# A change to a kernel

A Trainium2 kernel in raw Bass for eight cores. Each change is traced through the code before it is run; then its result is given, and at the end why.

## The inputs

From the reference program:

~~~python
D_MODEL = 1024
BATCH = 1
SEQ = 512
DEPTH = 1
MEM_LEN = 256
EPS = 1e-6
M_HEADS = 4
M_INNER = 2 * D_MODEL
M_HD = M_INNER // M_HEADS
M_CONV = 4
M_CHUNK = 128
A_HEADS = 8
A_QK = D_MODEL // 16
A_V = 2 * A_QK
A_WIDTH = A_HEADS * A_V
Q_BLOCK = 128
X_HEADS = 4
X_HD = D_MODEL // X_HEADS
X_WIDTH = X_HEADS * X_HD
REL_BUCKETS = 32
REL_MAX_DIST = 128
D_FF = 2816
N_BRANCH = 3
IN_SIZES = [M_INNER, M_INNER, M_HEADS, M_HEADS,
            A_HEADS * 2 * A_QK, A_HEADS * 2 * A_QK, A_WIDTH,
            X_WIDTH, N_BRANCH * D_MODEL]
IN_WIDTH = sum(IN_SIZES)
IN_SPLITS = [int(s) for s in np.cumsum(IN_SIZES)[:-1]]
kernel_name = 'hybrid_mlstm_diffattn_xattn_block'
~~~

The reference program's inputs, by name, type and shape, before any split over the cores:

~~~text
x: float32 [1, 512, 1024]
mem: float32 [1, 256, 1024]
positions: int32 [512]
rel_bias: float32 [32, 8]
ffn1_norm: float32 [1, 1024]
ffn1_w_gu: float32 [1, 1024, 5632]
ffn1_w_down: float32 [1, 2816, 1024]
mix_norm: float32 [1, 1024]
mem_norm: float32 [1, 1024]
w_in: float32 [1, 1024, 11272]
b_if: float32 [1, 8]
b_gate: float32 [1, 3072]
m_conv_w: float32 [1, 4, 2048]
m_conv_b: float32 [1, 2048]
m_wq: float32 [1, 4, 512, 512]
m_wk: float32 [1, 4, 512, 512]
m_wv: float32 [1, 4, 512, 512]
m_head_norm: float32 [1, 2048]
a_lam_q1: float32 [1, 64]
a_lam_k1: float32 [1, 64]
a_lam_q2: float32 [1, 64]
a_lam_k2: float32 [1, 64]
a_head_norm: float32 [1, 1024]
w_mem_kv: float32 [1, 1024, 2048]
w_branch_m: float32 [1, 2048, 1024]
w_branch_a: float32 [1, 1024, 1024]
w_branch_x: float32 [1, 1024, 1024]
w_out: float32 [1, 1024, 1024]
ffn2_norm: float32 [1, 1024]
ffn2_w_gu: float32 [1, 1024, 5632]
ffn2_w_down: float32 [1, 2816, 1024]
final_norm: float32 [1024]
~~~

## The kernel

This version passes the check below. Parts that the changes do not touch are left out, as marked.

~~~python
from contextlib import ExitStack
import numpy as np
import concourse.bass as bass
from concourse import mybir
F32 = mybir.dt.float32
F32R = mybir.dt.float32r
BF16 = mybir.dt.bfloat16
I32 = mybir.dt.int32
ALU = mybir.AluOpType
ACT = mybir.ActivationFunctionType
AX = mybir.AxisListType
CORES = 8
P = 128
S = 512
Q = S // CORES
OWN = slice(S - Q, S)
D = 1024
KD = D // P
# ... lines 19 to 21 left out
COLS = 256
# ... lines 23 to 26 left out
M_HEADS = 4
M_INNER = 2 * D
M_HD = M_INNER // M_HEADS
MK = M_HD // P
XM = M_HEADS * MK
# ... lines 32 to 34 left out
X_HD = D // X_HEADS
# ... lines 36 to 38 left out
A_SCALE = A_QK ** -0.5
X_SCALE = X_HD ** -0.5
HIDE = -1e30
KEYS4 = S // 4
QSTEP = 16
BSTEPS = Q // QSTEP
HALF = D // 2
C_XM, C_O, C_IF = 0, M_INNER, 2 * M_INNER
C_QA = C_IF + 2 * M_HEADS
C_KA, C_VA, C_QX, C_G = C_QA + D, C_QA + 2 * D, C_QA + 3 * D, C_QA + 4 * D
F_ROW = 32
GU = F // COLS
PARTS = ((0, 4), (4, 8), (8, GU))
LAST = len(PARTS) - 1
MEM_UNITS = (5, 6, 8, 9)
# ... lines 54 to 60 stand in the diff
    if h + 1 < M_HEADS:
        return ("xm", 2 * (h + 1)), ("xm", 2 * (h + 1) + 1)
    return (("ka", 0), ("ka", 1)) if h + 1 == M_HEADS else (("ka", 2), ("ka", 3))
def next_fill(h):
    return fill_blocks(h + 1)[0] if h + 1 < M_HEADS else ("ka", 2)
def fill_shape(name):
    return name, f"w_{name[0]}", name[1], KD, COLS, True
def side_blocks(h):
    if h == QA_HEAD:
        return [(("qa", c), "w_qa", c, 2, D, False) for c in range(4)]
    return [(("g", GATE[h], c), "w_g", 4 * GATE[h] + c, 2, D, False) for c in range(4)]
def weight_blocks():
    order = []
    def split(name, tensor, index, kts=KD, cols=COLS):
# ... lines 75 to 80 stand in the diff
            split(("up1", i), "gu1", GU + i)
            if i + 1 < GU:
                split(("gate1", i + 1), "gu1", i + 1)
        for c in range(4):
            split(("down1", p, c), f"down1_{p}", c, 2 * (hi - lo))
    split(("if", 0), "w_if", 0, KD, P)
    order.append(fill_shape(("xm", 0)))
    for c in range(4):
        plain(("qx", c), "w_qx", c, 2, D)
    order.append(fill_shape(("xm", 1)))
    for h in range(X_HEADS):
        plain(("xk", h), "w_xk", h, 2, D)
    for h in range(M_HEADS):
        if h:
            plain(("wv", h - 1), "wv", h - 1, MK, M_HD)
        f0, f1 = fill_blocks(h)
        order.append(fill_shape(f0))
# ... lines 98 to 123 stand in the diff
    for i in range(GU + 2):
        if i < GU:
            for kh in range(2):
                plain(("gu2", i, kh), "gu2", 2 * i + kh, 4, 2 * COLS)
        if i >= 2:
            plain(("down2", i - 2), "down2", i - 2, 2, D)
    return order
BLOCKS = weight_blocks()
NUMBER = {b[0]: n for n, b in enumerate(BLOCKS)}
SPLIT = [n for n, b in enumerate(BLOCKS) if b[5]]
SPLIT_NO = {n: i for i, n in enumerate(SPLIT)}
HALVED = [b[0] for b in BLOCKS if b[0][0] in ("down1", "xm", "ka")]
HALF_NO = {name: i for i, name in enumerate(HALVED)}
def hi_slots():
    held = [-1] * HI_SLOTS
    out = []
    for i, n in enumerate(SPLIT):
        later = i - SPLIT_NO[NUMBER[("if", 0)]] - 1
        slot = (later % HI_SLOTS) if later < 0 else later % HI_LATER
        out.append((slot, held[slot]))
        held[slot] = n
    return out
# ... lines 146 to 152 stand in the diff
    held = [-1 if gate is None else NUMBER[gate] for _, gate in SLOTS]
    loads = [0] * len(SLOTS)
    out = []
    for n in range(len(BLOCKS)):
        slot = min((s for s in range(len(SLOTS)) if held[s] < n), key=lambda s: held[s])
        loads[slot] += 1 if n else 0
        out.append((slot, loads[slot], held[slot]))
        held[slot] = n
    return out
RING = ring()
TURNS = ["qx"] + [f"x{_h}" for _h in range(X_HEADS)]
for _h in range(M_HEADS):
    TURNS += [f"q{_h}"] + ([f"y{_h - 1}"] if _h else []) + [f"k{_h}"] + ([] if _h else ["yx"]) + (["qa"] if _h == QA_HEAD else []) + [f"p{_h}"]
TURNS += [f"y{M_HEADS - 1}"]
TURN = {n: i for i, n in enumerate(TURNS)}
ROWS = [n for n in TURNS if n[0] != "y" or n == "yx"]
ROW = {n: i for i, n in enumerate(ROWS)}
# ... lines 170 to 181 left out
def build_in(nc, t, ctx):
# ... lines 183 to 185 left out
    def at(name, kb, shape, dtype=F32):
        return nc.alloc_sbuf_tensor_at(name, shape, dtype, offset=base + int(kb * KB))
# ... lines 188 to 204 left out
    smalls = at("smalls", 116.5, [P, 64])
# ... lines 206 to 226 left out
    xo = at("xo", 200, [P, HALF])
    h_own = at("h_own", 202, [P, KD, Q])
    mem_tok = at("mem_tok", 120, [P, MT, D])
# ... lines 230 to 233 left out
    g_sig = at("g_sig", 0, [P, 3, HALF])
    ym = at("ym", 6, [P, XM, Q])
    q_x = at("q_x", 10, [P, KD, Q])
    yx = at("yx", 12, [P, KD, Q])
# ... lines 238 to 255 left out
    tok = [at(f"tok{i}", 96 + 2 * i, [P, HALF]) for i in range(2)]
    q_f = at("q_f", 100, [P, MK, Q])
    qk_f = at("qk_f", 101, [P, MK, Q])
    s_w = at("s_w", 102, [P, NT, Q])
    s_row = at("s_row", 110.5, [P, COLS])
    pv_f = at("pv_f", 103, [P, MK, Q])
    qa_bd = at("qa_bd", 104, [P, A_HEADS, P])
    o_f = at("o_f", 108, [P, COLS])
    y_t = at("y_t", 109, [P, COLS])
    junk = at("junk", 110, [P, COLS], BF16)
    ka = [at(f"ka{i}", 48 + 2 * i, [P, S]) for i in range(A_HEADS)]
    x_tok = at("x_tok", 64, [P, NT, D])
    bias_sb = [at(f"bias_sb{i}", 80 + 2 * i, [P, S]) for i in range(4)]
# ... lines 269 to 279 stand in the diff
    act2 = [at(f"act2_{i}", 110.5 + 0.5 * i, [P, P]) for i in range(2)]
    fin_gain = at("fin_gain", 14, [P, HALF])
    y_out = at("y_out", 0, [P, HALF])
    w_raw = [at(f"w_raw{i}", kb, [P, 2048]) for i, (kb, _) in enumerate(SLOTS)]
    w_lo = [at(f"w_lo{i}", kb, [P, 2048], F32R) for i, (kb, _) in enumerate(SLOTS)]
    w_hi = [at(f"w_hi{i}", 176 + 8 * i, [P, 2048], F32R) for i in range(HI_SLOTS)]
    ident = cst[:, C_IDENT:C_IDENT + P]
    ident_r = at("ident_r", 207, [P, P], F32R)
    fold = cst[:, C_FOLD:C_FOLD + P]
    stack = cst[:, C_FOLD:C_FOLD + Q]
    mask = cst[:, C_MASK:C_MASK + Q]
    bias_dram = nc.dram_tensor("bias_dram", [A_HEADS * 4, Q, KEYS4], F32, kind="Internal").ap()
    pair = [ctx.enter_context(nc.psum_tensor(f"pair{i}", [P, 2, S], F32)) for i in range(4)]
    def bank(b):
        return pair[b // 2][:, b % 2, :]
# ... lines 295 to 305 left out
    hi_made, lo_made, block_done, half_done = sem("hi_made"), sem("lo_made"), sem("block_done"), sem("half_done")
# ... lines 307 to 330 left out
    tok_made, y_tok_made, tok_turned, fm_made = sem("tok_made"), sem("y_tok_made"), sem("tok_turned"), sem("fm_made")
    xm_made, tap_made, conv_made, silu_made = sem("xm_made"), sem("tap_made"), sem("conv_made"), sem("silu_made")
    o_made, bg_loaded, g_added, g_sig_made = sem("o_made"), sem("bg_loaded"), sem("g_added"), sem("g_sig_made")
# ... lines 334 to 344 left out
    bm_used, bx_used = sem("bm_used"), sem("bx_used")
# ... lines 346 to 352 left out
    def done(engine, name):
        engine.wait_ge(block_done, NUMBER[name] + 1)
    def tile_done(engine, name, j):
        if j == 0:
            engine.wait_ge(half_done, HALF_NO[name] + 1)
        else:
            done(engine, name)
    @block.sync
    def _(sp):
# ... lines 362 to 368 left out
        for n, (name, tensor, index, kts, cols, _) in enumerate(BLOCKS):
# ... lines 370 to 374 left out
            sp.dma_start(w_raw[slot][:, 0:kts * cols].rearrange("p (k c) -> p k c", c=cols), t[tensor][index])\
# ... lines 376 to 378 left out
        for half in range(2):
# ... lines 380 to 383 left out
    def _(pool):
# ... lines 385 to 401 left out
        for half in range(2):
            pool.dma_start(g_sig[half_rows(half), :, :].rearrange("q b c -> q (b c)"),
                           t["b_gate"][half:half + 1, :].to_broadcast([Q, 3 * HALF])).then_inc(bg_loaded, 16)
        done(pool, ("xv", 3))
# ... lines 406 to 415 left out
        for half in range(2):
            pool.dma_start(fin_gain[half_rows(half), :], t["fin_gain"][half:half + 1, :].to_broadcast([Q, HALF]))\
# ... lines 418 to 421 left out
    def _(act):
        a = nc.scalar
        chain = [0]
        def link(ins):
            chain[0] += 1
            ins.then_inc(chain_a, 1)
            act.wait_ge(chain_a, chain[0])
        def hi(n):
# ... lines 430 to 438 left out
        def ahead(name):
            hi(SPLIT[SPLIT_NO[NUMBER[name]] + AHEAD])
        def hi_of(name):
            hi(NUMBER[name])
        def ln_table():
            link(a.activation(smalls[:, 49:50], eps_c[:, 0:1], ACT.Ln))
        def rsqrt_mean(count, out, ln, src, n):
            ln_table()
            act.wait_ge(norm_summed, count)
            link(a.activation(ln, src, ACT.Ln, bias=eps_c[:, 0:1], scale=1.0 / n))
            a.activation(out, ln, ACT.Exp, scale=-0.5).then_inc(root_made, 1)
        act.wait_ge(consts_made, 3)
        a.activation(smalls[:, 48:49], eps_c[:, 0:1], ACT.Square)
        act.wait_ge(gains_loaded, 16)
        def x_hi(k):
# ... lines 454 to 456 left out
            a.activation(h_hl[:, 0, k, :], xT[:, k, :], ACT.Copy, scale=pcol("ffn1_norm", k)).then_inc(x_hi_made, 1)
# ... lines 458 to 466 left out
        hi(1)
        for g in range(4):
            a.activation(sq[:, 2 * g:2 * g + 2, :], xT[:, 2 * g:2 * g + 2, :], ACT.Square).then_inc(sq_made, 1)
        rsqrt_mean(ROOT["ffn1"], rinv[:, :], lnv[:, :], bank(4), D)
# ... lines 471 to 475 left out
        def mem_rows(n):
            act.wait_ge(mem_turned, n + 1)
            a.activation(mem_tok[:, n // 2, n % 2 * HALF:(n % 2 + 1) * HALF], bank(6), ACT.Copy).then_inc(mem_tok_made, 1)
# ... lines 479 to 483 left out
        for p, (lo, hi_) in enumerate(PARTS):
            for i in range(lo, hi_):
# ... lines 486 to 491 left out
                a.activation(act_hl[:, 0, 2 * (i - lo):2 * (i - lo) + 2, :], act_f[:, :, :], ACT.Copy)\
                    .then_inc(act_hi_made, 1)
                if i == 1:
                    act.wait_ge(mem_loaded, 16)
                    a.activation(mem_sq[:, :, :], mem_f[:, :, :], ACT.Square).then_inc(mem_sq_made, 1)
                if i == 2:
                    rsqrt_mean(ROOT["mem"], mem_rinv, lnv[:, 0:MEM], bank(5)[:, 0:MEM], D)
                if i in MEM_UNITS:
                    mem_rows(MEM_UNITS.index(i))
# ... lines 501 to 504 left out
            for m in range(KD):
                if m % 2 == 0:
                    ahead(("down1", p, m // 2))
                if p == LAST:
                    act.wait_ge(x_added, p * KD + m + 1)
                    a.activation(h_hl[:, 0, m, :], xT[:, m, :], ACT.Copy, scale=pcol("mix_norm", m)).then_inc(h_hi_made, 1)
                    if m >= 3:
                        act.wait_ge(mix_sq_added, m - 2)
                    a.activation(sqb[m % 2][:, :] if m else sq_sum[:, :], xT[:, m, :], ACT.Square)\
                        .then_inc(mix_sq_made, 1)
        act.wait_ge(bias_stored, 64 * BSTEPS)
        rsqrt_mean(ROOT["mix"], mix_rinv[:, :], lnv[:, :], bank(2), D)
        act.wait_ge(xo_turned, 1)
        a.activation(xo[:, :], bank(6), ACT.Copy).then_inc(xo_made, 1)
        def rows(name, src):
            i = ROW[name]
            if i >= 2:
                act.wait_ge(tok_turned, TURN[ROWS[i - 2]] + 1)
            a.activation(tok[i % 2][:, 0:src.shape[1]], src, ACT.Copy).then_inc(tok_made, 1)
        def tap3(x):
            h, e = divmod(x, MK)
            act.wait_ge(xm_made, x + 1)
            a.activation(xc[h % 2][:, e, :], xm_f[h % 2][:, e, 3:3 + S], ACT.Identity, bias=pcol("m_conv_b", x),
                         scale=pcol("m_conv_w", 16 * 3 + x)).then_inc(tap_made, 1)
# ... lines 529 to 543 left out
        link(a.activation(g_a[:, :], g_a[:, :], ACT.Exp, scale=-1.0))
# ... lines 545 to 547 left out
        done(act, ("qx", 3))
# ... lines 549 to 554 left out
        for h in range(2):
            done(act, ("xk", h))
# ... lines 557 to 559 left out
        for h in range(2, X_HEADS):
            done(act, ("xk", h))
# ... lines 562 to 565 left out
        silu(3)
        def x_exps():
            act.wait_ge(x_max, 1)
            for p in range(2):
                ins = a.activation(p_x[:, p, :], bank(3)[:, p * MEM:(p + 1) * MEM], ACT.Exp,
                                   bias=smalls[:, 18 + p:19 + p], scale=X_SCALE, accum_out=smalls[:, 20 + p:21 + p])
            ins.then_inc(x_exp, 1)
        def x_turns():
            act.wait_ge(x_turned, 1)
            a.activation(x_T[:, :, :, :].rearrange("p a b c -> p (a b c)"), bank(3), ACT.Copy).then_inc(x_T_made, 1)
        def pm_copy(n):
            act.wait_ge(pm_summed, n + 1)
            a.activation(pm[n // 2][:, n % 2 * 2:n % 2 * 2 + 2, :],
                         bank(2 + n % 2).rearrange("p (k c) -> p k c", k=2), ACT.Copy).then_inc(pm_made, 1)
# ... lines 580 to 586 stand in the diff
            link(a.activation(smalls[:, 41:42], bank(7)[:, 386:387], ACT.Ln, bias=eps_c[:, 0:1], scale=1.0 / M_HD))
            a.activation(smalls[:, 42:43], smalls[:, 41:42], ACT.Exp, scale=-0.5).then_inc(rms_made, 1)
        for h in range(M_HEADS):
            f0, f1 = fill_blocks(h)
            more = h + 1 < M_HEADS
            x0 = MK * (h + 1)
            def after_tile(f, j):
                if more:
                    tap3(x0 + 2 * f + j)
            if h:
                act.wait_ge(pv_ready, h)
                rows(f"p{h - 1}", bank(6)[:, COLS:])
            after_tile(0, 0)
            if h:
# ... lines 601 to 608 left out
            done(act, ("wq", h))
# ... lines 610 to 612 left out
            done(act, ("o", h, 1))
            if h:
                act.wait_ge(y_tok_made, h)
            a.activation(o_f[:, :], bank(4)[:, 0:COLS], ACT.Sigmoid).then_inc(o_made, 1)
            if h == 0:
                x_turns()
                for n in range(4):
                    pm_copy(n)
            token_major(h, 0)
            done(act, ("wk", h))
            rows(f"k{h}", bank(5)[:, 0:COLS])
            token_major(h, 1)
            if h == 0:
                done(act, ("xv", 3))
                rows("yx", bank(3))
            hi_of(f1)
            token_major(h, 2)
            if h == QA_HEAD:
# ... lines 631 to 637 stand in the diff
            token_major(h, 3)
            act.wait_ge(scored, h + 1)
            a.activation(s_row[:, :], bank(6)[:, 0:COLS], ACT.Copy).then_inc(s_row_made, 1)
            if more:
                silu(x0 + 2)
            after_tile(1, 1)
            if more:
                silu(x0 + 3)
        def exps(e):
            act.wait_ge(a_shifted, e + 1)
            a.activation(probs[e % 2][:, :], probs[e % 2][:, :], ACT.Exp, bias=smalls[:, 8 + e % 2:9 + e % 2],
                         scale=A_SCALE, accum_out=smalls[:, 10 + e % 2:11 + e % 2]).then_inc(a_exp, 1)
        def x_tok_copy(i):
            act.wait_ge(xt2_summed, i + 1)
            st, c = divmod(i, 2)
            a.activation(x_tok[:, st, c * HALF:(c + 1) * HALF], bank(2 - i % 2 * 2), ACT.Copy,
                         scale=r_tok[:, st:st + 1]).then_inc(xt2_made, 1)
# ... lines 655 to 659 left out
        def a_rms(half):
            done(act, ("va", 2 * half + 1))
            sq2, ln2 = smalls[:, 24 + 2 * half:26 + 2 * half], smalls[:, 56 + 2 * half:58 + 2 * half]
            for j in range(2):
                ins = a.activation(junk[:, j * P:(j + 1) * P], bank(4 + half)[:, j * P:(j + 1) * P], ACT.Square,
# ... lines 665 to 667 left out
            link(a.activation(ln2, sq2, ACT.Ln, bias=eps_c[:, 0:1], scale=1.0 / P))
            a.activation(smalls[:, 28 + 2 * half:30 + 2 * half], ln2, ACT.Exp, scale=-0.5).then_inc(a_r_made, 1)
# ... lines 670 to 693 left out
        def mg_copy(n):
            act.wait_ge(mg_turned, n + 1)
            a.activation(mg[:, 4 * n:4 * n + 4, :], turned(6 + n), ACT.Copy).then_inc(mg_made, 1)
        def rms(first, out):
            for n in range(2):
                act.wait_ge(x2_made, first + n + 1)
                a.activation(m_t[:, quarter(n)], xo[:, quarter(n)], ACT.Square,
# ... lines 701 to 703 left out
            link(a.activation(smalls[:, 45:46], bank(7)[:, 386:387], ACT.Ln, bias=eps_c[:, 0:1], scale=1.0 / D))
            a.activation(out, smalls[:, 45:46], ACT.Exp, scale=-0.5).then_inc(root_made, 1)
# ... lines 706 to 712 left out
        for i in range(GU + 1):
            if i < GU:
                done(act, ("gu2", i, 1))
                if i >= 2:
                    act.wait_ge(act2_made, i - 1)
                a.activation(gs2[i % 2][:, :], bank(i % 2)[:, 0:P], ACT.Silu, scale=smalls[:, 46:47])\
# ... lines 719 to 723 left out
    def _(dve):
        v = nc.vector
        chain = [0]
        def link(ins):
            chain[0] += 1
            ins.then_inc(chain_d, 1)
            dve.wait_ge(chain_d, chain[0])
        def lo(n):
# ... lines 732 to 737 left out
        def ahead(name):
            lo(SPLIT[SPLIT_NO[NUMBER[name]] + AHEAD])
        def lo_of(name):
            lo(NUMBER[name])
        def cols_bc(cols, tiles):
            return cols.unsqueeze(2).to_broadcast([P, tiles, Q])
        def positions():
# ... lines 745 to 755 left out
            v.scalar_tensor_tensor(out=pos_r[:, :], in0=pos_hf[:, :], scalar=65536.0, in1=pos_lf[:, :], op0=ALU.mult,
                                   op1=ALU.add).then_inc(pos_made, 1)
# ... lines 758 to 797 left out
        def scale_gate(i):
            done(dve, ("gate1", i))
# ... lines 800 to 808 left out
        lo(1)
        for g in range(1, 4):
            dve.wait_ge(sq_made, g + 1)
            link(v.tensor_tensor(sq[:, 0:2, :], sq[:, 0:2, :], sq[:, 2 * g:2 * g + 2, :], ALU.add))
        v.tensor_tensor(sq[:, 0, :], sq[:, 0, :], sq[:, 1, :], ALU.add).then_inc(sq_added, 1)
# ... lines 814 to 817 left out
        def add_square(m):
# ... lines 819 to 821 left out
            v.tensor_tensor(sq_sum[:, :], sq_sum[:, :], sqb[m % 2][:, :], ALU.add).then_inc(mix_sq_added, 1)
        for p, (first, last) in enumerate(PARTS):
            for i in range(first, last):
# ... lines 825 to 831 left out
                done(dve, ("up1", i))
# ... lines 833 to 839 left out
                if i == 1:
                    dve.wait_ge(mem_sq_made, 1)
                    for n in (4, 2, 1):
                        ins = v.tensor_tensor(mem_sq[:, 0:n, :], mem_sq[:, 0:n, :], mem_sq[:, n:2 * n, :], ALU.add)
# ... lines 844 to 856 left out
            for m in range(KD):
# ... lines 858 to 860 left out
                v.scalar_tensor_tensor(out=xT[:, m, :], in0=bank(4 + m % 4), scalar=0.5, in1=xT[:, m, :],
                                       op0=ALU.mult, op1=ALU.add).then_inc(x_added, 1)
# ... lines 863 to 872 left out
        link(v.tensor_scalar(g_pen[:, :], valid[0:M_HEADS, :], -1.0, -HIDE, ALU.add, ALU.mult))
# ... lines 874 to 884 left out
        def taps(x):
            h, e = divmod(x, MK)
            dve.wait_ge(tap_made, x + 1)
            for tap in range(3):
                ins = v.scalar_tensor_tensor(out=xc[h % 2][:, e, :], in0=xm_f[h % 2][:, e, tap:tap + S],
                                             scalar=pcol("m_conv_w", 16 * tap + x), in1=xc[h % 2][:, e, :],
                                             op0=ALU.mult, op1=ALU.add)
# ... lines 892 to 894 left out
        def turned_copy(name, dst, b=7, tiles=MK):
            dve.wait_ge(tok_turned, TURN[name] + 1)
            v.tensor_copy(dst, turned(b, tiles)).then_inc(fm_made, 1)
        xm_copy(0)
        done(dve, ("if", 0))
# ... lines 900 to 904 left out
        link(v.scalar_tensor_tensor(out=g_a[:, :], in0=g_f[:, :], scalar=0.0, in1=g_a[:, :], op0=ALU.min,
                                    op1=ALU.subtract))
        link(v.tensor_tensor(g_a[:, :], g_a[:, :], g_val[:, :], ALU.mult))
        link(v.tensor_tensor_scan(g_b[:, :], one_row[:, :], g_a[:, :], 0.0, ALU.mult, ALU.add))
        link(v.tensor_tensor(g_i[:, :], g_i[:, :], g_b[:, :], ALU.subtract))
        link(v.tensor_tensor(g_i[:, :], g_i[:, :], g_pen[:, :], ALU.add))
# ... lines 911 to 931 left out
        for h in range(M_HEADS):
            for st in range(NT):
                src, c = bank(6)[:, h * Q:(h + 1) * Q], tokc[:, st, h:h + 1]
                if st < NT - 1:
                    ins = v.tensor_scalar(wT[:, h, st, :], src, c, None, ALU.add)
                else:
                    ins = v.scalar_tensor_tensor(out=wT[:, h, st, :], in0=src, scalar=c, in1=mask, op0=ALU.add,
                                                 op1=ALU.add)
        ins.then_inc(w_arg, 1)
        link(v.tensor_tensor(smalls[:, 6:7], smalls[:, 3:4], smalls[:, 2:3], ALU.subtract))
        link(v.tensor_scalar(lamc[Q:P, :], smalls[Q:P, 6:7], -LAM_INIT, None, ALU.add))
# ... lines 943 to 953 left out
        def yx_copy():
            dve.wait_ge(tok_turned, TURN["yx"] + 1)
            for p in range(2):
                ins = v.tensor_copy(yx[:, 4 * p:4 * p + 4, :].rearrange("p (a j) q -> p j a q", a=2),
                                    bank(7)[:, p * MEM:(p + 1) * MEM].rearrange("p (j a q) -> p j a q", j=2, a=2))
            ins.then_inc(fm_made, 1)
        def pv_copy(h):
            dve.wait_ge(pv_ready, h + 1)
            den, d = bank(7)[:, 384:385], smalls[:, 38:39]
            link(v.scalar_tensor_tensor(out=d, in0=den, scalar=-1.0, in1=em_c[:, h:h + 1], op0=ALU.mult, op1=ALU.max))
            link(v.tensor_tensor(d, den, d, ALU.max))
            v.reciprocal(smalls[:, 36:37], d).then_inc(den_made, 1)
            turned_copy(f"p{h}", pv_f[:, :, :])
        def y_tok(h):
            dve.wait_ge(o_made, h + 1)
# ... lines 969 to 975 stand in the diff
            v.tensor_tensor(ym[:, MK * h:MK * (h + 1), :], turned(7), cols_bc(pcol("m_head_norm", MK * h, MK), MK),
                            ALU.mult).then_inc(fm_made, 1)
        def qa_copy():
            dve.wait_ge(zeros_made, 1)
            dve.wait_ge(tok_turned, TURN["qa"] + 1)
            for half in range(2):
                r = half_rows(half)
                ins = v.tensor_copy(qa_bd[r, :, r], turned(7, A_HEADS)[r])
            ins.then_inc(fm_made, 1)
        def ka_copy(e):
            tile_done(dve, ("ka", e // 2), e % 2)
            v.tensor_tensor(ka[e][:, :], bank(e % 2), mix_rinv[:, :], ALU.mult).then_inc(ka_made, 1)
        for h in range(M_HEADS):
# ... lines 989 to 1016 left out
            if h != QA_HEAD:
                if h == 0:
                    dve.wait_ge(bg_loaded, 32)
                b = GATE[h]
                done(dve, ("g", b, 3))
                v.tensor_tensor(g_sig[:, b, :], bank(4), g_sig[:, b, :], ALU.add).then_inc(g_added, 1)
# ... lines 1023 to 1027 left out
                taps(x0 + 2)
            else:
                ka_copy(2)
            dve.wait_ge(s_turned, h + 1)
            if h == 0:
                dve.wait_ge(w_made, 1)
            for half in range(2):
                st = slice(2 * half, 2 * half + 2)
                keys = bank(6)[:, COLS:].rearrange("p (j a q) -> p a j q", a=2, q=Q)[:, half]
                ins = v.scalar_tensor_tensor(out=s_w[:, st, :], in0=keys, scalar=M_SCALE, in1=wT[:, h, st, :],
                                             op0=ALU.mult, op1=ALU.mult)
            ins.then_inc(sw_made, 1)
            if more:
                xm_copy(x0 + 3)
# ... lines 1042 to 1047 stand in the diff
            if e >= 2:
                dve.wait_ge(a_turned, e - 1)
            top = smalls[:, 12 + e % 2:13 + e % 2]
            link(v.tensor_tensor_reduce(probs[e % 2][:, :], bank(4 + e % 2), bias_sb[e % 4][:, :], 1.0, HIDE * 10,
                                        ALU.add, ALU.max, top))
            v.tensor_scalar(smalls[:, 8 + e % 2:9 + e % 2], top, -A_SCALE, None, ALU.mult).then_inc(a_shifted, 1)
        def mix(e):
            dve.wait_ge(a_exp, e + 1)
            r = smalls[:, 14 + e % 2:15 + e % 2]
            link(v.reciprocal(r, smalls[:, 10 + e % 2:11 + e % 2]))
            link(v.tensor_tensor(r, r, lamc[:, :], ALU.mult))
            v.tensor_scalar(probs[e % 2][:, :], probs[e % 2][:, :], r, None, ALU.mult).then_inc(a_mixed, 1)
        def a_sum(e):
            dve.wait_ge(a_turned, e + 1)
            two = bank(6 + e % 2).rearrange("p (k a q) -> p k a q", a=2, q=Q)
            v.tensor_reduce(a_T[e // 4][:, :, e % 4, :], two.rearrange("p k a q -> p k q a"), AX.X, ALU.add)\
                .then_inc(a_T_made, 1)
        def a_norm(half):
            dve.wait_ge(a_r_made, half + 1)
            rr = smalls[:, 28 + 2 * half:30 + 2 * half].unsqueeze(2).to_broadcast([P, 2, P])
            v.tensor_tensor(a_row[half][:, :].rearrange("p (j c) -> p j c", c=P),
                            bank(4 + half)[:, 0:COLS].rearrange("p (j c) -> p j c", c=P), rr, ALU.mult)\
                .then_inc(a_row_made, 1)
# ... lines 1071 to 1081 left out
        y_tok(M_HEADS - 1)
        mix(0)
        mix(1)
        ka_copy(6)
        y_m(M_HEADS - 1)
        ka_copy(7)
        for e in range(0, A_HEADS, 2):
            if e:
                mix(e)
                mix(e + 1)
            a_sum(e)
            a_sum(e + 1)
            if e + 2 < A_HEADS:
                shift(e + 2)
# ... lines 1096 to 1112 stand in the diff
            v.tensor_tensor(merged[:, c], merged[:, c], m_t[:, c], ALU.add).then_inc(merged_made, 1)
        done(dve, ("out", 3))
        for n in range(2):
            v.tensor_tensor(xo[:, quarter(n)], bank(4)[:, quarter(n)], xo[:, quarter(n)], ALU.add).then_inc(x2_made, 1)
        for n in range(2):
            tiles = slice(4 * n, 4 * n + 4)
            dve.wait_ge(n_turned, n + 1)
            v.tensor_tensor(n_f[:, tiles, :], turned(6 + n), cols_bc(pcol("ffn2_norm", 4 * n, 4), 4), ALU.mult)\
                .then_inc(n_ready, 1)
        dve.wait_ge(root_made, ROOT["ffn2"])
        for i in range(GU):
            dve.wait_ge(g2_silu, i + 1)
            if i >= 2:
                dve.wait_ge(act2_turned, i - 1)
            v.scalar_tensor_tensor(out=act2[i % 2][:, :], in0=bank(i % 2)[:, P:2 * P], scalar=smalls[:, 46:47],
                                   in1=gs2[i % 2][:, :], op0=ALU.mult, op1=ALU.mult).then_inc(act2_made, 1)
        done(dve, ("down2", GU - 1))
        dve.wait_ge(x2_made, 2)
        for n in range(2):
            c = quarter(n)
            v.scalar_tensor_tensor(out=xo[:, c], in0=bank(5)[:, c], scalar=0.5, in1=xo[:, c], op0=ALU.mult,
                                   op1=ALU.add).then_inc(x2_made, 1)
# ... lines 1135 to 1140 left out
    def _(pe):
# ... lines 1142 to 1153 left out
        def own(name, out, x, k0=0, first=True, last=True, heads=None):
            n = NUMBER[name]
            kts, cols = BLOCKS[n][3:5]
            slot, loads, _ = RING[n]
            pe.wait_ge(raw_loaded[slot], 16 * loads)
            w = w_raw[slot][:, 0:kts * cols].rearrange("p (k h c) -> p k h c", k=kts, h=2)
            for k in range(kts):
                for half in range(2):
                    tile = x(k0 + k) if heads is None else x[:, k, heads + half, :]
                    ins = mm(out[half_rows(half), :], tile, w[:, k, half, :], start=first and k == 0,
                             stop=last and k == kts - 1, tile_position=(0, half * Q))
            ins.then_inc(block_done, 1)
        def h_tile(k):
            return h_own[:, k, :]
        def turn(name):
            n = TURN[name]
            if name[0] == "y" and name != "yx":
                pe.wait_ge(y_tok_made, int(name[1]) + 1)
                src = y_t
            else:
                if name[0] == "p":
                    pe.wait_ge(den_made, int(name[1]) + 1)
                pe.wait_ge(tok_made, ROW[name] + 1)
                src = tok[ROW[name] % 2]
            if n:
                pe.wait_ge(fm_made, n)
            for j in range(4 if name in ("qx", "qa", "yx") or name[0] == "x" else 2):
# ... lines 1181 to 1255 left out
        for p, (lo, hi) in enumerate(PARTS):
            for i in range(lo, hi):
# ... lines 1258 to 1263 left out
                elif i < BSTEPS:
# ... lines 1265 to 1268 left out
                if i in MEM_UNITS:
                    mem_turn(MEM_UNITS.index(i))
# ... lines 1271 to 1274 left out
            def act_tile(k):
                pe.wait_ge(act_ready, lo + k // 2 + 1)
            for m in range(KD):
# ... lines 1278 to 1282 left out
                elif m == 2:
# ... lines 1284 to 1288 left out
                elif m > 1:
# ... lines 1290 to 1322 left out
        for c in range(4):
            own(("qx", c), bank(3), h_tile, 2 * c, c == 0, c == 3)
# ... lines 1325 to 1327 left out
        def xk_block(h):
            if h == 0:
                pe.wait_ge(fm_made, TURN["qx"] + 1)
            elif h == 1:
                pe.wait_ge(root_made, ROOT["mix"])
            else:
                pe.wait_ge(tok_made, ROW[f"x{h - 2}"] + 1)
            own(("xk", h), bank(3 - h % 2), lambda k: q_x[:, 2 * h + k, :])
# ... lines 1336 to 1357 left out
        def x_scores():
            pe.wait_ge(fm_made, TURN["x3"] + 1)
            pe.wait_ge(tok_made, ROW["x3"] + 1)
# ... lines 1361 to 1391 left out
            w = w_raw[slot][:, :].rearrange("p (k h c) -> p k h c", k=4, h=2)
            for k in range(4):
                for half in range(2):
                    e = 2 * p + half
                    ins = mm(bank(3)[half_rows(half), p * X_HD:(p + 1) * X_HD], pm[k0 // 4][:, k, e * Q:(e + 1) * Q],
                             w[:, k, half, :], start=k0 + k == 0, stop=k0 + k == KD - 1, tile_position=(0, half * Q))
            ins.then_inc(block_done, 1)
        def token_major(h, st):
            n = NT * h + st
            if n:
                pe.wait_ge(xt_made, n)
            for e in range(MK):
                ins = nc.tensor.transpose(bank(2)[:, e * P:(e + 1) * P],
# ... lines 1405 to 1417 stand in the diff
                    xm_tile(MK * (h + 1) + 2 * f + j, late)
                else:
                    ka_tile(2 * f + j, late)
            fill_tile(0, 0, lambda: turn(f"p{h - 1}" if h else "x2"))
            if h:
                head_num(h - 1)
            else:
                turn("x3")
            fill_tile(0, 1)
            if h:
                head_fold(h - 1)
            else:
                x_scores()
            pe.wait_ge(silu_made, MK * (h + 1))
            if h == 0:
                pe.wait_ge(w_arg, 1)
            own(("wq", h), bank(5)[:, 0:COLS], lambda k: xc[h % 2][:, k, OWN])
            if h and h - 1 != QA_HEAD:
                pe.wait_ge(g_sig_made, h)
            own(("o", h, 0), bank(4)[:, 0:COLS], h_tile, 0, True, False)
            if h == 0:
                x_turn()
            turn(f"q{h}")
            own(("o", h, 1), bank(4)[:, 0:COLS], h_tile, 4, False, True)
            if h == 0:
# ... lines 1443 to 1448 stand in the diff
            if h:
                turn(f"y{h - 1}")
            token_major(h, 1)
# ... lines 1452 to 1457 stand in the diff
                    turn(f"k{h}")
                    token_major(h, 2)
# ... lines 1460 to 1465 stand in the diff
            for k in range(MK):
                for half in range(2):
                    ins = mm(bank(6)[half_rows(half), 0:COLS], qk_f[:, k, :],
                             xc[h % 2][:, k, half * COLS:(half + 1) * COLS], start=k == 0, stop=k == MK - 1,
                             tile_position=(0, half * Q))
            ins.then_inc(scored, 1)
            def turn_scores():
                pe.wait_ge(s_row_made, h + 1)
                for j in range(2):
                    ins = nc.tensor.transpose(bank(6)[:, COLS + j * P:COLS + (j + 1) * P], s_row[:, j * P:(j + 1) * P],
# ... lines 1476 to 1481 stand in the diff
            for st in range(NT):
                x_rows = xm_tok[:, st, :].rearrange("p (j a c) -> p a j c", a=2, c=P)
                for half in range(2):
                    mm(pv[half_rows(half), :, :], s_w[:, st, :], x_rows[:, half], start=st == 0, stop=st == NT - 1,
                       tile_position=(0, half * Q))
            for st in range(NT):
                for half in range(2):
                    ins = mm(bank(7)[half_rows(half), 384:385], s_w[:, st, :], ones[:, 0:1], start=st == 0,
                             stop=st == NT - 1, tile_position=(0, half * Q))
            ins.then_inc(pv_ready, 1)
        def scores(e):
            pe.wait_ge(ka_made, e + 1)
            if e == 0:
                pe.wait_ge(fm_made, TURN["qa"] + 1)
                pe.wait_ge(g_sig_made, 3)
# ... lines 1497 to 1499 left out
        def turn_probs(e):
# ... lines 1501 to 1503 left out
            elif e == 1:
                pe.wait_ge(fm_made, TURN[f"y{M_HEADS - 1}"] + 1)
# ... lines 1506 to 1508 left out
        def turn_x(i):
            st, c = divmod(i, 2)
            if i >= 2:
                pe.wait_ge(xt2_made, i - 1)
            elif i == 1:
                pe.wait_ge(ka_made, 7)
            for j in range(4):
                for part in range(2):
                    ins = mm(bank(2 - i % 2 * 2)[:, j * P:(j + 1) * P],
                             h_hl[:, part, 4 * c + j, st * P:(st + 1) * P], ident_r[:, :], start=part == 0, stop=part == 1)
            ins.then_inc(xt2_summed, 1)
        def mix_x(n):
            half, p = divmod(n, 4)
            pe.wait_ge(a_T_made, 4 * half + 4)
            pe.wait_ge(ka_made, A_HEADS)
            pe.wait_ge(xt2_made, 8)
            if n >= 2:
                pe.wait_ge(xa_made, n - 1)
            for j in range(2):
                k = 2 * p + j
                for st in range(NT):
                    ins = mm(bank(1 - n % 2)[:, j * COLS:(j + 1) * COLS], x_tok[:, st, k * P:(k + 1) * P],
                             a_T[half][:, st, :, :].rearrange("p h q -> p (h q)"), start=st == 0, stop=st == NT - 1)
            ins.then_inc(xa_summed, 1)
        def va_block(half, j):
            pe.wait_ge(xa_made, 4 * half + 4)
            pe.wait_ge(a_shifted, 7 + half)
            own(("va", 2 * half + j), bank(4 + half)[:, j * P:(j + 1) * P], xa[half], heads=2 * j)
        def turn_heads(half):
            pe.wait_ge(a_row_made, half + 1)
            pe.wait_ge(a_T_made, A_HEADS)
# ... lines 1540 to 1553 stand in the diff
        head_fold(M_HEADS - 1)
        scores(0)
# ... lines 1556 to 1605 stand in the diff
        def turn_rows(b, src, n):
            for j in range(2):
                c = n * COLS + j * P
                ins = nc.tensor.transpose(bank(b)[:, j * P:(j + 1) * P], src[:, c:c + P], ident)
            return ins
        for n in range(2):
            pe.wait_ge(merged_made, n + 1)
            turn_rows(6 + n, merged, n).then_inc(mg_turned, 1)
        for c in range(4):
            if c % 2 == 0:
                pe.wait_ge(mg_made, c // 2 + 1)
            own(("out", c), bank(4), lambda k: mg[:, k, :], 2 * c, c == 0, c == 3)
        for n in range(2):
# ... lines 1619 to 1630 left out
        for i in range(GU + 2):
            if i < GU:
                if i >= 2:
                    pe.wait_ge(act2_made, i - 1)
                for kh in range(2):
                    if i == 0:
                        pe.wait_ge(n_ready, kh + 1)
                    own(("gu2", i, kh), bank(i % 2)[:, 0:2 * P], lambda k: n_f[:, k, :], 4 * kh, kh == 0, kh == 1)
# ... lines 1639 to 1642 left out
            if i >= 2:
                pe.wait_ge(act2_ready, i - 1)
                own(("down2", i - 2), bank(5), lambda k: act2_T[:, k, :], 2 * (i - 2), i == 2, i == GU + 1)
# ... lines 1646 to 1665 left out
def constants():
    slot, q = np.arange(P)[:, None], np.arange(Q)[None, :]
    eye, own = np.eye(P, dtype=np.float32), np.eye(Q, dtype=np.float32)
    hidden = np.where(slot <= P - Q + q, 0.0, HIDE).astype(np.float32)
    return np.concatenate([eye, np.tile(own, (2, 2)), hidden], axis=1)
def layer_arrays(a):
    w_in = a["w_in"]
    gates = np.zeros((D, P), np.float32)
    gates[:, 0:M_HEADS] = w_in[:, C_IF:C_IF + M_HEADS]
    gates[:, F_ROW:F_ROW + M_HEADS] = w_in[:, C_IF + M_HEADS:C_QA]
    gu2 = a["ffn2_w_gu"].reshape(D, 2, GU, 2, P).transpose(0, 2, 3, 1, 4).reshape(D, GU, 2 * COLS)
    w_o = w_in[:, C_O:C_IF].reshape(D, M_HEADS, M_HD)
    w_g = w_in[:, C_G:].reshape(D, 3, D)
    out = {
        "gu1": column_blocks(a["ffn1_w_gu"], COLS),
        "gu2": np.concatenate([own_blocks(gu2[:, i], 4) for i in range(GU)]),
        "w_xk": np.concatenate([own_blocks(halved(w.T), 2) for w in np.split(a["w_mem_kv"][:, 0:D], X_HEADS, axis=1)]),
        "w_xv": np.concatenate([own_blocks(w, 4) for w in np.split(a["w_mem_kv"][:, D:], 2, axis=1)]),
# ... lines 1684 to 1688 left out
        "w_va": np.concatenate([own_blocks(w, KD) for w in np.split(w_in[:, C_VA:C_QX], 4, axis=1)]),
        "w_qx": own_blocks(halved(w_in[:, C_QX:C_G]), 2),
        "wq": head_blocks(a["m_wq"]), "wk": head_blocks(a["m_wk"].transpose(0, 2, 1)), "wv": head_blocks(a["m_wv"]),
        "w_bm": own_blocks(halved(a["w_branch_m"]), 2), "w_ba": own_blocks(halved(a["w_branch_a"]), 2),
# ... lines 1693 to 1697 left out
    for p, (lo, hi) in enumerate(PARTS):
        out[f"down1_{p}"] = column_blocks(a["ffn1_w_down"][lo * COLS:hi * COLS], COLS)
    out["par"] = np.concatenate([a[name].reshape(-1, P).T for name in PAR], axis=1)
    out["cst"] = constants()
    out["b_gate"] = halved(a["b_gate"].reshape(3, D)).reshape(3, 2, HALF).transpose(1, 0, 2).reshape(2, 3 * HALF)
    out["fin_gain"] = halved(a["final_norm"].reshape(1, D)).reshape(2, HALF)
# ... lines 1704 to 1706 left out
    before = np.concatenate([rb[0:1], rb[:-1]])
# ... lines 1708 to 1716 left out
def kernel(**inputs):
# ... lines 1718 to 1729 left out
    t["out"] = nc.dram_tensor("out", (Q, D), F32, kind="ExternalOutput").ap()
    build(nc, t)
    r = _run(nc, [{f"in_{n}": x for n, x in m.items()} for m in maps], core_ids=list(range(CORES)))
    rows = [r.results[core]["out"] for core in range(CORES)]
    return np.concatenate(rows).reshape(1, S, D)
~~~

## The check

Each version is built for the chip and then run in the instruction-level simulator with its race detector on. The run must end, and the outputs must be finite and agree with the reference within bounds. A version can fail by a data race, a semaphore race, a deadlock, NaN or inf, wrong values, a read of memory that it has not written, or a refusal by the build. The simulator fills memory that was never written with NaN and refuses most reads of bytes that still belong to an earlier tile.

## Change 1, to the kernel above

~~~diff
--- before.py
+++ after.py
@@ -54,7 +54,11 @@
 X_PARTS = ((0, 1), (1, 2), (2, 4), (4, 6), (6, 8))
 AHEAD = 2
 QA_HEAD = 2
-GATE = {0: 0, 1: 1, 3: 2}
+GATE = {0: 2, 1: 0, 3: 1}
+BRANCH = {1: [("bx", c) for c in range(4)], 2: [("bm", 0), None, ("bm", 1)], 3: [("bm", m) for m in range(2, 6)]}
+def branch_at(h, place):
+    names = BRANCH.get(h, [])
+    return names[place] if place < len(names) else None
 HI_SLOTS, HI_LATER = 3, 2
 ROOT = {name: i + 1 for i, name in enumerate(("ffn1", "mem", "mix", "ffn2", "final"))}
 def fill_blocks(h):
@@ -75,6 +79,10 @@
         order.append((name, tensor, index, kts, cols, True))
     def plain(name, tensor, index, kts, cols):
         order.append((name, tensor, index, kts, cols, False))
+    def branch(h, place):
+        name = branch_at(h, place)
+        if name:
+            plain(name, f"w_{name[0]}", name[1], 2, D)
     split(("gate1", 0), "gu1", 0)
     for p, (lo, hi) in enumerate(PARTS):
         for i in range(lo, hi):
@@ -98,26 +106,26 @@
         plain(("wq", h), "wq", h, MK, M_HD)
         for c in range(2):
             plain(("o", h, c), "w_o", 2 * h + c, 4, M_HD)
+        branch(h, 0)
         plain(("wk", h), "wk", h, MK, M_HD)
+        branch(h, 1)
         if h == 0:
             for c in range(4):
                 plain(("xv", c), "w_xv", c, 4, 2 * X_HD)
         order.extend(side_blocks(h))
+        branch(h, 2)
         order.append(fill_shape(f1))
+        branch(h, 3)
     plain(("wv", M_HEADS - 1), "wv", M_HEADS - 1, MK, M_HD)
     for name in fill_blocks(M_HEADS):
         order.append(fill_shape(name))
     def values(half):
         for c in (2 * half, 2 * half + 1):
             plain(("va", c), "w_va", c, KD, COLS)
-    def branch(name, lo, hi):
-        for c in range(lo, hi):
-            plain((name, c), f"w_{name}", c, 2, D)
-    branch("bm", 0, 5)
     values(0)
-    branch("bm", 5, 8)
     values(1)
-    branch("bx", 0, 4)
+    for m in (6, 7):
+        plain(("bm", m), "w_bm", m, 2, D)
     for name in ("ba", "out"):
         for c in range(4):
             plain((name, c), f"w_{name}", c, 2, D)
@@ -146,7 +154,7 @@
 HI = hi_slots()
 SLOTS = ([(144 + 8 * i, None) for i in range(4)] + [(136, ("up1", 3)), (192, ("if", 0))]
          + [(128, ("wq", 0)), (120, ("wk", 0))] + [(176 + 8 * i, ("ka", 3)) for i in range(2)]
-         + [(16 + 8 * i, ("bm", 1)) for i in range(4)]
+         + [(16 + 8 * i, ("va", 0)) for i in range(4)]
          + [(80, ("va", 0)), (88, ("va", 0)), (48, ("va", 1)), (64, ("va", 2)), (72, ("va", 2)), (96, ("va", 2)),
             (56, ("va", 3))])
 def ring():
@@ -269,11 +277,11 @@
     probs = [at(f"probs{i}", 88 + 2 * i, [P, S]) for i in range(2)]
     a_T = [at(f"a_T{i}", 92 + 4 * i, [P, NT, 4, Q]) for i in range(2)]
     xa = [at(f"xa{i}", 48 + 8 * i, [P, KD, 4, Q]) for i in range(2)]
-    a_row = [at(f"a_row{i}", 10 + i, [P, COLS]) for i in range(2)]
+    a_row = [at(f"a_row{i}", 12 + i, [P, COLS]) for i in range(2)]
     ya = at("ya", 108, [P, A_HEADS, Q])
-    merged = at("merged", 6, [P, HALF])
+    merged = at("merged", 10, [P, HALF])
     m_t = at("m_t", 8, [P, HALF])
-    mg = at("mg", 10, [P, KD, Q])
+    mg = at("mg", 6, [P, KD, Q])
     n_f = at("n_f", 12, [P, KD, Q])
     act2_T = at("act2_T", 104, [P, KF, Q])
     gs2 = [at(f"gs2_{i}", 109.5 + 0.5 * i, [P, P]) for i in range(2)]
@@ -580,7 +588,7 @@
         def head_sq(h):
             done(act, ("wv", h))
             act.wait_ge(den_made, h + 1)
-            a.activation(junk[:, :], bank(3)[:, 0:COLS], ACT.Square, scale=smalls[:, 36:37],
+            a.activation(junk[:, :], bank(6)[:, 0:COLS], ACT.Square, scale=smalls[:, 36:37],
                          accum_out=smalls[:, 40:41]).then_inc(y_sq_made, 1)
         def head_rms(h):
             act.wait_ge(y_folded, h + 1)
@@ -631,7 +639,7 @@
                 done(act, ("qa", 3))
                 rows("qa", bank(4))
             else:
-                act.wait_ge(g_added, GATE[h] + 1)
+                act.wait_ge(g_added, list(GATE).index(h) + 1)
                 a.activation(g_sig[:, GATE[h], :], g_sig[:, GATE[h], :], ACT.Sigmoid).then_inc(g_sig_made, 1)
             hi_of(next_fill(h))
             after_tile(1, 0)
@@ -969,7 +977,7 @@
             dve.wait_ge(rms_made, h + 1)
             rr = smalls[:, 37:38]
             link(v.tensor_tensor(rr, smalls[:, 36:37], smalls[:, 42:43], ALU.mult))
-            v.scalar_tensor_tensor(out=y_t[:, :], in0=bank(3)[:, 0:COLS], scalar=rr, in1=o_f[:, :], op0=ALU.mult,
+            v.scalar_tensor_tensor(out=y_t[:, :], in0=bank(6)[:, 0:COLS], scalar=rr, in1=o_f[:, :], op0=ALU.mult,
                                    op1=ALU.mult).then_inc(y_tok_made, 1)
         def y_m(h):
             dve.wait_ge(tok_turned, TURN[f"y{h}"] + 1)
@@ -1042,6 +1050,10 @@
                 taps(x0 + 3)
             else:
                 ka_copy(3)
+            if h == 1:
+                dve.wait_ge(g_sig_made, 1)
+                done(dve, ("bx", 3))
+                v.tensor_tensor(merged[:, :], bank(3), g_sig[:, 2, :], ALU.mult).then_inc(bx_used, 1)
         def shift(e):
             dve.wait_ge(a_scored, e + 1)
             dve.wait_ge(bias_loaded[e % 4], 32 * (e // 4 + 1))
@@ -1096,17 +1108,15 @@
                 shift(e + 3)
         a_norm(0)
         ya_copy(0)
+        a_norm(1)
         dve.wait_ge(g_sig_made, 3)
         done(dve, ("bm", 7))
-        v.tensor_tensor(merged[:, :], bank(3), g_sig[:, 0, :], ALU.mult).then_inc(bm_used, 1)
-        a_norm(1)
+        link(v.tensor_tensor(m_t[:, :], bank(3), g_sig[:, 0, :], ALU.mult))
+        dve.wait_ge(bx_used, 1)
+        v.tensor_tensor(merged[:, :], merged[:, :], m_t[:, :], ALU.add).then_inc(bm_used, 1)
         ya_copy(1)
-        done(dve, ("bx", 3))
-        link(v.tensor_tensor(m_t[:, :], bank(2), g_sig[:, 2, :], ALU.mult))
+        done(dve, ("ba", 3))
         dve.wait_ge(bm_used, 1)
-        v.tensor_tensor(merged[:, :], merged[:, :], m_t[:, :], ALU.add).then_inc(bx_used, 1)
-        done(dve, ("ba", 3))
-        dve.wait_ge(bx_used, 1)
         for n in range(2):
             c = quarter(n)
             link(v.tensor_tensor(m_t[:, c], bank(1)[:, c], g_sig[:, 1, c], ALU.mult))
@@ -1405,13 +1415,26 @@
                                           xm_f[h % 2][:, e, 3 + st * P:3 + (st + 1) * P], ident)
             ins.then_inc(xt_turned, 1)
         def head_num(h):
-            if h == 0:
-                pe.wait_ge(tok_made, ROW["yx"] + 1)
             pe.wait_ge(fm_made, TURN[f"p{h}"] + 1)
-            own(("wv", h), bank(3)[:, 0:COLS], lambda k: pv_f[:, k, :])
+            own(("wv", h), bank(6)[:, 0:COLS], lambda k: pv_f[:, k, :])
         def head_fold(h):
             pe.wait_ge(y_sq_made, h + 1)
             mm(bank(7)[:, 386:387], fold, smalls[:, 40:41], start=True, stop=True).then_inc(y_folded, 1)
+        def branch(h, place):
+            name = branch_at(h, place)
+            if name and name[0] == "bx":
+                c = name[1]
+                if c == 0:
+                    pe.wait_ge(fm_made, TURN["yx"] + 1)
+                own(name, bank(3), lambda k: yx[:, k, :], 2 * c, c == 0, c == 3)
+            elif name:
+                bm_block(name[1])
+        def bm_block(m):
+            if m == 0:
+                pe.wait_ge(bx_used, 1)
+            if m % 2 == 0:
+                pe.wait_ge(fm_made, TURN[f"y{m // 2}"] + 1)
+            own(("bm", m), bank(3), lambda k: ym[:, k, :], 2 * m, m == 0, m == 7)
         for h in range(M_HEADS):
             def fill_tile(f, j, late=None):
                 if h + 1 < M_HEADS:
@@ -1443,6 +1466,7 @@
                 for n in range(4):
                     pm_sum(n)
                 pe.wait_ge(pm_made, 3)
+            branch(h, 0)
             token_major(h, 0)
             pe.wait_ge(fm_made, TURN[f"q{h}"] + 1)
             own(("wk", h), bank(5)[:, 0:COLS], lambda k: q_f[:, k, :])
@@ -1452,6 +1476,7 @@
             if h == 0:
                 for c in range(4):
                     xv_block(c)
+            branch(h, 1)
             pe.wait_ge(o_made, h + 1)
             for c, b in enumerate(side_blocks(h)):
                 if c == 2:
@@ -1460,6 +1485,7 @@
                 if c == 3 and h == 0:
                     turn("yx")
                 own(b[0], bank(4), h_tile, 2 * c, c == 0, c == 3)
+            branch(h, 2)
             fill_tile(1, 0, (lambda: turn("qa")) if h == QA_HEAD else None)
             token_major(h, 3)
             pe.wait_ge(fm_made, TURN[f"k{h}"] + 1)
@@ -1476,6 +1502,7 @@
                                               ident)
                 ins.then_inc(s_turned, 1)
             fill_tile(1, 1, turn_scores)
+            branch(h, 3)
             pe.wait_ge(sw_made, h + 1)
             pe.wait_ge(xt_made, NT * (h + 1))
             pv = bank(6)[:, COLS:].rearrange("p (j c) -> p j c", c=P)
@@ -1540,14 +1567,6 @@
             for j in range(2):
                 ins = nc.tensor.transpose(bank(6 + half)[:, j * P:(j + 1) * P], a_row[half][:, j * P:(j + 1) * P], ident)
             ins.then_inc(ya_turned, 1)
-        def bm_block(m):
-            if m == 0:
-                pe.wait_ge(y_tok_made, M_HEADS)
-            elif m == 6:
-                pe.wait_ge(fm_made, TURN[f"y{M_HEADS - 1}"] + 1)
-            own(("bm", m), bank(3), lambda k: ym[:, k, :], 2 * m, m == 0, m == 7)
-        def bx_block(c):
-            own(("bx", c), bank(2), lambda k: yx[:, k, :], 2 * c, c == 0, c == 3)
         ka_tile(4, lambda: turn(f"p{M_HEADS - 1}"))
         head_num(M_HEADS - 1)
         ka_tile(5)
@@ -1556,50 +1575,42 @@
         scores(1)
         ka_tile(6)
         turn(f"y{M_HEADS - 1}")
+        turn_x(0)
         ka_tile(7)
         turn_probs(0)
         turn_probs(1)
         scores(2)
         scores(3)
-        for i in range(4):
+        for i in range(1, 8):
             turn_x(i)
-        bm_block(0)
         turn_probs(2)
         turn_probs(3)
         scores(4)
         scores(5)
-        for i in range(4, 8):
-            turn_x(i)
-        bm_block(1)
         mix_x(0)
+        mix_x(1)
         turn_probs(4)
         turn_probs(5)
         scores(6)
         scores(7)
-        mix_x(1)
-        bm_block(2)
         mix_x(2)
-        bm_block(3)
+        mix_x(3)
         turn_probs(6)
         turn_probs(7)
-        mix_x(3)
-        bm_block(4)
         mix_x(4)
         va_block(0, 0)
         va_block(0, 1)
         mix_x(5)
-        bm_block(5)
         mix_x(6)
+        mix_x(7)
+        turn_heads(0)
         bm_block(6)
-        turn_heads(0)
-        mix_x(7)
-        bm_block(7)
         va_block(1, 0)
         va_block(1, 1)
+        bm_block(7)
         for c in range(4):
-            bx_block(c)
-        turn_heads(1)
-        for c in range(4):
+            if c == 2:
+                turn_heads(1)
             if c % 2 == 0:
                 pe.wait_ge(ya_made, c // 2 + 1)
             own(("ba", c), bank(1), lambda k: ya[:, k, :], 2 * c, c == 0, c == 3)
~~~

### Trace

1. Hunks in diff order.
- GATE becomes {0:2, 1:0, 3:1}. BRANCH spreads bx over head 1, bm0 and bm1 over head 2, and bm2..5 over head 3.
- weight_blocks: `branch(h, place)` adds these blocks at four places. The tail becomes `values(0)`, `values(1)`, bm6, bm7, then ba and out.
- SLOTS: the four slots at 16..48 KB are gated by ("va",0) instead of ("bm",1).
- a_row moves 10→12, merged 6→10, mg 10→6.
- head_sq and y_tok read bank 6 columns 0..255 instead of bank 3.
- ACT: the g_added count is now the index in GATE.
- DVE: merged = bank 3 × g_sig[2] at the end of head 1 (bx_used). The bm product is added later (bm_used). a_norm(1) moves earlier.
- PE: wv writes bank 6; branch and bm_block sit inside the head loop; bx writes bank 3; the tail is reordered.

2. GATE counts. DVE adds gates at heads 0, 1 and 3, so g_added goes 1, 2, 3. ACT waits `list(GATE).index(h) + 1`, which is 1, 2, 3 for h = 0, 1, 3. The first sigmoid fills g_sig[2], and DVE's `wait_ge(g_sig_made, 1)` before reading `g_sig[:, 2, :]` covers exactly that.

3. Could wv in bank 6 meet another user? For head 1, head_num(0) waits `fm_made, TURN["p0"] + 1`. That implies tok_made for p0, so ACT's read of `bank(6)[:, COLS:]` has ended. s_row(0) was read before turn_scores. The next PE write to bank 6 is head 1's scores, and `turn("y0")` comes before it with `pe.wait_ge(y_tok_made, 1)`, so DVE's read is over. For head 3, turn("y3") waits y_tok_made 4 before turn_probs(0) writes bank 6. Covered.

4. Bank 3. bx0 waits `fm_made, TURN["yx"] + 1`, which follows ACT's `rows("yx", bank(3))`. bx0..3 form one chain with start on c == 0. bm0 waits `bx_used, 1`, so its start cannot overtake DVE's read. No printed user of bank 3 remains in heads 2 and 3. The y waits: bm0 needs y0 (turned in head 1), bm2 needs y1 (turned in head 2), bm4 at place 2 of head 3 needs y2, whose turn precedes it on PE, and bm6 needs y3. The DVE lines that place y_m(0..2) are left out.

5. Does DVE's `done(dve, ("bx", 3))` close a cycle? PE reaches bx3 at branch(1, 3), just before `sw_made`. DVE raised sw_made(2) earlier in head 1, and PE's needs before that are met by earlier DVE code as printed. No cycle appears.

6. Memory. g_sig 0..6, ym 6..10, merged 10..12, yx 12..14. merged lands on q_x, last read in head 0. a_row (12, 13) lands on yx, last read by bx3. m_t 8..10 lands on ym tiles 8..15 and is written after `done(dve, ("bm", 7))`. mg 6..8 is written after merged is turned. All fit by placement.

7. Slots at 16..48 gated by va0: turn_x(1..7) and all ka tiles precede va_block(0,0) on PE, so whatever turn_x reads there is finished.

8. Order of BLOCKS against order on PE, since `own` ends in `ins.then_inc(block_done, 1)` and `done` waits `NUMBER[name] + 1`. The counter names a block only if PE runs them in list order.
- Head 1, list: o0, o1, bx0, wk, bx1, g×4, bx2, fill, bx3. PE: the same.
- Head 2: bm0 after o, bm1 after qa; place 1 is None on both sides. Same.
- Head 3: bm2, bm3, bm4, bm5 at the same four places. Same.
- Tail, with V = NUMBER[("va",0)]. List: va0=V, va1=V+1, va2=V+2, va3=V+3, bm6=V+4, bm7=V+5.
- Tail on PE: `va_block(0, 0)`, `va_block(0, 1)`, mix_x(5..7), turn_heads(0), `bm_block(6)`, `va_block(1, 0)`, `va_block(1, 1)`, `bm_block(7)`.
These differ: bm6 runs ahead of va2 and va3.

9. Values. After va1, block_done = V+2. After bm6 it is V+3, after va2 V+4, after va3 V+5, after bm7 V+6. ACT's a_rms(1) does `done(act, ("va", 3))`, a wait for V+4. That is met when va2 ends, with va3 not yet complete.

10. Does another wait hold ACT back? The printed a_rms starts with that `done` and then reads `bank(4 + half)[:, j * P:(j + 1) * P]` for j = 0, 1, so bank 5 columns 0..255. va_block(1,1) writes `bank(5)[:, P:2 * P]`. Its waits are xa_made 8 and a_shifted 8, both already met at va_block(1,0), so nothing makes PE wait for ACT either. The read of columns 128..255 is unordered with the write, and ACT and PE touch one bank and quadrant together. The Trainium skill's PSUM page calls that a bank collision, an error with wrong data. Lines 665 to 667 are left out, but they follow the first read in the loop.

11. A second effect: the ring treats va2 as finished at V+3, which bm6 supplies. A later load whose `held` is va2 may overwrite its raw slot while PE still reads it. The same shift lets va3's slot go at V+4. Those loads come some way down the list, and SP runs ahead.

12. Could the swap deadlock instead? SP loads va2, va3, then bm6. bm6 takes the slot with the smallest `held`. About eight ungated slots cycle then, so `held` is near V-4, done before va0. bm6 therefore loads without va2 having run. bm7 is similar. No hang. DVE's `done(dve, ("bm", 7))` waits V+6, which only bm7 itself reaches, so that read is right.

13. Weighing: banks, gates and addresses close. The swapped tail order gives a certain missing order between va3's matmuls into bank 5 and ACT's squares of bank 5, plus a possible overwrite of va2's or va3's weights. Wrong values would be a consequence, but the race detector meets the unordered access first. The forecast is a data race.

Verdict before the run: it fails with a data race (chance of passing: 4 in 100).

### Result

The version failed with a data race.

~~~text
PsumBankConflict: PSUM bank conflict (core 0): Activation READ(pair2) and the earlier PE WRITE(pair2) both use PSUM bank 5, partitions 0-31, and nothing orders them: the earlier instruction is PE instruction #3112 and engine Activation is only synchronized with PE instructions through #3109.
Prior Instruction I-5758 :  PE Matmult out=[dt.float32@pair2_set+640:[[1024, 64], [1, 128]]] in=[dt.float32@w_raw5_169_set+256:[[2048, 128], [1, 128]], dt.float32@xa1_149_set+384:[[2048, 128], [1, 64]]] start_tensor_calc=False stop_tensor_calc=False tile_size=(128, 64) tile_position=(0, 0) 
Current Instruction I-1165 : ACT Activation wait:S[block_done]>=109 out=[dt.bfloat16@junk_130_set:[[256, 128], [1, 128]], dt.float32@smalls_66_set+26:[[64, 128], [1, 1]]] in=[dt.float32@pair2_set+512:[[1024, 128], [1, 128]], 0, 1, 0] func=ActivationFunctionType.Square 
~~~

## Trying a fix

Steps 8 to 10 found this fault. The message's `wait:S[block_done]>=109` is V+4, the wait for va3. PE #3109 is va2's last matmul; PE #3112, writing `pair2+640` (bank 5, column 128), belongs to va3, `va_block(1, 1)`. Moving `bm_block(6)` behind it makes PE follow `weight_blocks`, with `RING` unchanged.

~~~diff
--- before.py
+++ after.py
@@ -1605,7 +1605,7 @@
         mix_x(7)
         turn_heads(0)
-        bm_block(6)
         va_block(1, 0)
         va_block(1, 1)
+        bm_block(6)
         bm_block(7)
         for c in range(4):
~~~

PE now retires va2, va3, bm6 and bm7 as listed, so count 109 means va3 is complete, and a weight slot is released only by its own block. No semaphore total or address changes, and bm6's wait for y3 is long met. What remains is the risk of a fault past the stop: the new addresses of `merged`, `mg` and `a_row`, or the loads gated by va0. Steps 6 and 7 hold as printed, so a pass is likely. Chance of passing: 86 in 100.

The patched version passed the check.

The pass confirms that PE's tail in list order removes the conflict; the patched version was not run on a chip. It cures the fault, since count 109 now comes from va3. It gives up `bm_block(6)` as work between `turn_heads(0)` and `va_block(1, 0)`. Listing bm6 between va1 and va2 in `weight_blocks` would mend it too and keep that place. The forecast's slot release rests on SP's left-out wait.

## Why change 1 failed

`own` ends in `ins.then_inc(block_done, 1)`, and `done` waits `NUMBER[name] + 1`, so a count names a block only if PE runs the blocks in list order. This rule comes from the code.

Before the change the two tails agreed: va0, va1, bm5, bm6, bm7, va2, va3 in the list and on PE. After it PE ran bm6 ahead of va2 and va3, so va2's end supplied the count 109 that `a_rms(1)` awaits for va3, and ACT could read bank 5 while va3 wrote it.

A chip would be harmed. The Trainium skill's PSUM page says a TensorE write and a ScalarE read in one bank and quadrant raise PSUM_COLLISION and can return wrong data. The j = 1 Square could also take partial sums.

The trace in hindsight. The forecast was right. Steps 8 to 10 decided it, and they hold.

Step 10's list of waits leaves out `raw_loaded` inside `own`; that wait holds PE for a weight load, not for ACT. Step 6 puts the last read of q_x in head 0, but the only printed read is in `xk_block`, whose blocks are listed before head 0; any later read would stand in left-out lines. Step 4's placing of y_m rested on left-out lines.

Step 11's early slot release rested on SP's unprinted wait, and the failing run did not show it; the patched version's PE order matches the list, so there the shift of counts behind it is gone. The result settles the doubt of step 10, not that of step 11.

To carry over. When a change moves blocks whose completions share one counter and whose waits use list position, write the list and the issuing engine's order side by side to the end. At the first mismatch, find which block really supplies each awaited count.
